# Hybrid attention and RG-LRU layer step with gated feed-forward network

A Trainium2 kernel in Tile, and a series of changes to it. Each change is traced through the code, then its result is given.

Much of the kernel is emitted by Python generators that a small clock model, `Sched`, resumes: `S.poll()` after each matmul of the weight products continues those whose time is at or below the modelled tensor time `S.now`. Weights stream through four `wr` buffers on SP, are split into high and low `F32R` parts in six `wh`/`wl` buffers, and each product is three matmuls accumulated in PSUM tiles of tags `"d"`, `"sc"`, `"pt"` and others. Activations live in 39 arena slots handed out first in, first out, and spill to DRAM scratch such as `d_h`. The first six feed-forward blocks are plain products, the remaining sixteen go in pairs through a seven-product scheme over halves of 272 columns, and the down projection then runs in three column chunks. Dependencies follow the order in which the code writes the instructions, so the moment at which a generator resumes decides which access comes first.

## The inputs

The reference program's inputs, by name, type and shape:

~~~text
x_prompt: float32 [1, 1024, 1024]
x_sample: float32 [1, 64, 1024]
c_prompt: float32 [1, 1024]
c_sample: float32 [1, 1024]
cache_k: float32 [1, 1, 128, 4, 64]
cache_v: float32 [1, 1, 128, 4, 64]
state_conv: float32 [1, 1, 3, 1280]
state_h: float32 [1, 1, 1280]
w_ada: float32 [1, 1024, 6144]
b_ada: float32 [1, 6144]
g_pre_mix: float32 [1, 1024]
g_post_mix: float32 [1, 1024]
w_in: float32 [1, 1024, 6144]
attn_sinks: float32 [1, 16]
w_conv: float32 [1, 4, 1280]
b_conv: float32 [1, 1280]
w_rg_a: float32 [1, 10, 128, 128]
b_rg_a: float32 [1, 1280]
w_rg_x: float32 [1, 10, 128, 128]
b_rg_x: float32 [1, 1280]
rg_lambda: float32 [1, 1280]
w_attn_o: float32 [1, 1024, 1024]
w_rnn_o: float32 [1, 1280, 1024]
w_out: float32 [1, 1024, 1024]
g_pre_ffn: float32 [1, 1024]
g_post_ffn: float32 [1, 1024]
w_ffn_gate: float32 [1, 1024, 2816]
w_ffn_up: float32 [1, 1024, 2816]
w_ffn_down: float32 [1, 2816, 1024]
~~~

## The kernel

This version passes the check below. Parts that the changes do not touch are left out, as marked.

~~~python
from contextlib import ExitStack
import heapq
import math
import numpy as np
import concourse.bass as bass
import concourse.tile as tile
from concourse import mybir
from concourse._compat import with_exitstack
F32 = mybir.dt.float32
F32R = mybir.dt.float32r
AF = mybir.ActivationFunctionType
OP = mybir.AluOpType
P = 128
D = 1024
TP = 1024
TS = 64
T = TP + TS
NH = 16
KV = 4
HD = 64
GRP = 4
DR = 1280
NB = 10
DFF = 2816
EPS = 1e-6
CH = [(0, 364), (364, 728), (728, 1088)]
SEGS = [[(0, 364, 0)], [(0, 364, 0)], [(0, 296, 0), (296, 360, 1)]]
SLOT = 1096
NSLOT = 39
XW = 1092
YCH = [(0, 416), (416, 832), (832, T)]
YSEG = [[(0, 416, 0)], [(0, 416, 0)], [(0, TP - 832, 0), (TP - 832, T - 832, 1)]]
NF = DFF // P
NPLAIN = 6
DNK = [(0, 4), (4, 8), (8, 12), (12, 16), (16, 20), (20, 22)]
HALF = 272
PAIRS = (0, 2 * HALF)
V_GPRE, V_GPOST, V_GPREF, V_GPOSTF = 0, 8, 16, 24
V_BADA = 32
V_WCONV = 80
V_BCONV = 120
V_BA = 130
V_BX = 140
V_LAM = 150
V_H0 = 160
V_CONV0 = 170
V_SINK = 200
NV = 216
_SETS = {AF.Exp: 0, AF.Tanh: 0, AF.Sigmoid: 1, AF.Sqrt: 2, AF.Gelu_apprx_tanh: 3, AF.Silu: 4}
class Sched:
# ... lines 51 to 61 left out
    def now(self):
        return self.t["pe"]
    def spawn(self, gen, at=0.0):
        done = [False]
        def run():
            yield from gen
            done[0] = True
        heapq.heappush(self.heap, (max(at, self.now), self.n, run()))
        self.n += 1
        return done
    def poll(self):
        while self.heap and self.heap[0][0] <= self.now:
            w, _, g = heapq.heappop(self.heap)
            try:
                nxt = next(g)
            except StopIteration:
                continue
            heapq.heappush(self.heap, (max(nxt, w + 1e-3), self.n, g))
            self.n += 1
    def idle_until(self, done):
        while not done[0]:
            assert self.heap, "nothing left that could finish"
            self.t["pe"] = max(self.now, self.heap[0][0])
            self.poll()
    def idle_all(self):
        while self.heap:
            self.t["pe"] = max(self.now, self.heap[0][0])
            self.poll()
    def acq(self, tag, n=1):
        fr = self.locks[tag]
        while len(fr) < n or sorted(fr)[n - 1] > self.now:
            yield self.now + 0.1 if len(fr) < n else max(sorted(fr)[n - 1], self.now + 0.02)
        fr.sort()
        del fr[:n]
    def rel(self, tag, t=None):
        self.locks[tag].append(self.now if t is None else t)
    def _n(self, ap):
        n = 1
        for s in ap.shape[1:]:
            n *= s
        return n
    def _fin(self, eng, cost, after):
        self.t[eng] = max(self.t[eng], after) + cost
        return self.t[eng] + self.slack
    def mm(self, out, w, x, start, stop, fp32=False, conc=1, part=False):
        self.nc.tensor.matmul(out, lhsT=w, rhs=x, start=start, stop=stop, skip_group_check=part)
        n = self._n(x)
        m = w.shape[-1]
        c = n * (4 if fp32 else 1) * self.col
        c = max(c, 0.107 if m > 64 else 0.06) / conc + 0.0025
        self.t["pe"] += c + (0.087 if self.fp32 and not fp32 else 0.0)
        self.fp32 = fp32
    def tr(self, out, in_, ident):
        self.nc.tensor.transpose(out, in_, ident)
        self.t["pe"] += 0.109
        self.fp32 = True
    def act(self, out, in_, func, after=0.0, bias=0.0, scale=1.0, accum_out=None):
        kw = {}
        c = self._n(out) / 1.2e3 + 0.1
        if accum_out is not None:
            kw["accum_out"] = accum_out
            c += 0.09
        if not isinstance(bias, float):
            c += 0.09
        if not isinstance(scale, float):
            c += 0.09
        st = _SETS.get(func)
        if st is not None and st != self.set:
            self.set = st
            c += 1.3
        self.nc.scalar.activation(out, in_, func, bias=bias, scale=scale, **kw)
        return self._fin("act", c, after)
    def tt(self, out, a, b, op, after=0.0):
        self.nc.vector.tensor_tensor(out, a, b, op=op)
        return self._fin("dve", self._n(out) / 0.96e3 + 0.07, after)
    def stt(self, out, a, s, b, op0, op1, after=0.0):
        self.nc.vector.scalar_tensor_tensor(out, in0=a, scalar=s, in1=b, op0=op0, op1=op1)
        return self._fin("dve", self._n(out) / 0.96e3 + 0.13, after)
    def ts(self, out, a, s1, s2, op0, op1=None, after=0.0):
        if op1 is None:
            self.nc.vector.tensor_scalar(out, a, s1, None, op0=op0)
        else:
            self.nc.vector.tensor_scalar(out, a, s1, s2, op0=op0, op1=op1)
        return self._fin("dve", self._n(out) / 1.9e3 + 0.07, after)
    def cp(self, out, a, after=0.0):
        self.nc.vector.tensor_copy(out, a)
        return self._fin("dve", self._n(out) / 0.96e3 + 0.07, after)
    def rcp(self, out, a, after=0.0):
        self.nc.vector.reciprocal(out, a)
        return self._fin("dve", self._n(out) * 8 / 0.96e3 + 0.07, after)
    def dma(self, eng, out, in_, after=0.0):
        eng.dma_start(out=out, in_=in_)
        b = 4 * self._n(in_) * in_.shape[0]
        self.t["dma"] = max(self.t["dma"], after, self.now) + b / 360e3
        return self.t["dma"] + 2.2
class Slot:
    def __init__(self, arena, i, t):
        self.arena, self.i, self.t = arena, i, t
    def __getitem__(self, k):
        return self.t[k]
    def free(self):
        assert self.i is not None
        self.arena.free.append(self.i)
        self.i = None
class _Flat:
    def __init__(self, s):
        self.s = s
        self.t = s.t.rearrange("p a b -> p (a b)")
    def __getitem__(self, k):
        return self.t[k]
    def free(self):
        self.s.free()
class Arena:
    def __init__(self, pool, n):
        self.pool, self.free, self.cnt, self.low = pool, list(range(n)), 0, n
    def get(self, name, dt=F32, shape=None):
        assert self.free, f"no slot left for {name}"
        i = self.free.pop(0)
        self.low = min(self.low, len(self.free))
        self.cnt += 1
        t = self.pool.tile([P] + (shape or [SLOT]), dt, name=f"{name}_{self.cnt}", tag=f"slot{i}")
        return Slot(self, i, t)
def f32(ap):
    return ap.bitcast(F32)
@with_exitstack
def hybrid_step(ctx: ExitStack, tc: tile.TileContext, io):
    nc = tc.nc
    S = Sched(nc)
    const = ctx.enter_context(tc.tile_pool(name="const", bufs=1))
    wpool = ctx.enter_context(tc.tile_pool(name="w", bufs=2))
    arena_pool = ctx.enter_context(tc.tile_pool(name="arena", bufs=1))
    dpool = ctx.enter_context(tc.tile_pool(name="scratch", bufs=1, space=bass.MemoryType.DRAM))
    psum = ctx.enter_context(tc.tile_pool(name="psum", bufs=1, space=bass.MemoryType.PSUM))
    ctx.enter_context(tc.manual_schedule())
    A = Arena(arena_pool, NSLOT)
    CAP = {"d": 3, "sc": 2, "pt": 1, "po": 1, "ms": 1}
# ... lines 198 to 200 left out
    def ps(tag, cols=512):
        cnt[0] += 1
        return psum.tile([P, cols], F32, name=f"ps_{tag}{cnt[0]}", tag=tag, bufs=CAP[tag])
    d_xr = dpool.tile([NB, P, SLOT], F32, name="d_xr")
    d_ao = dpool.tile([8, 2, P, T], F32, name="d_ao")
    d_ro = dpool.tile([NB, 2, P, T], F32, name="d_ro")
    d_ga = dpool.tile([16, P, T], F32, name="d_ga")
    d_x2 = dpool.tile([8, P, T], F32, name="d_x2")
    d_h = dpool.tile([NF, 2, P, T], F32, name="d_h")
    vec = const.tile([P, NV], F32, name="vec")
    cT = const.tile([P, 8, 2], F32, name="cT")
    cs = const.tile([P, 8, 32], F32, name="cs")
    ident = const.tile([P, P], F32, name="ident")
    ones = const.tile([P, P], F32, name="ones")
    one2 = const.tile([P, 2, 32], F32, name="one2")
    sel = const.tile([P, 4, P], F32, name="sel")
    vs = [A.get("vs", F32, [4, 256]) for _ in range(3)]
    distm = vs[2][:, 2, :]
    bias = [vs[2][:, 3, :], const.tile([P, 256], F32, name="bias1")]
    mod = const.tile([P, 48, 2], F32, name="mod")
    gsm = const.tile([P, 8, 2], F32, name="gsm")
    gsf = const.tile([P, 8, 2], F32, name="gsf")
    ggm = const.tile([P, 8, 2], F32, name="ggm")
    ggf = const.tile([P, 8, 2], F32, name="ggf")
    s8 = const.tile([P, NB], F32, name="s8")
    nsink = const.tile([P, NH], F32, name="nsink")
    epst = const.tile([P, 1], F32, name="epst")
    spt = const.tile([P, 4, NB], F32, name="spt")
    cst = const.tile([P, NB, 2, 3], F32, name="cst")
    hst = const.tile([P, NB, 2], F32, name="hst")
    stt_s = const.tile([P, 8, 8], F32, name="stt_s")
    SP, QP = nc.sync, nc.gpsimd
# ... lines 233 to 240 left out
    class Stream:
        RAW, LIVE = 4, 6
        def __init__(self):
            self.raws, self.items, self.raw, self.ready = [], [], [], []
            self.i_load = self.i_free = self.i_split = self.i_use = self.i_done = 0
            self.sizes = []
            self.sums = None
        def add(self, ap, k, n=P, keep=False):
            c = 512 // n
            cuts = {6: (0, 3, 6), 10: (0, 4, 7, 10)}.get(k) or [*range(0, k, c), k]
            self.sizes.append(len(cuts) - 1)
            for a, b in zip(cuts, cuts[1:]):
                self.items.append((None, len(self.raws), n, keep))
                self.raws.append(ap[:, a * n:b * n])
        def add_pair(self, top, low):
            r = len(self.raws)
            h = top.shape[-1] // 2
            self.raws += [top[:, 0:h], low[:, 0:h], top[:, h:2 * h], low[:, h:2 * h]]
            for kind in ("11", "s1", "s2", "12", "s3", "s4", "22"):
                self.sizes.append(1)
                self.items.append((kind, r, P, False))
        def load(self, upto=None):
            while self.i_load < (upto or len(self.raws)) and self.i_load - self.i_free < self.RAW:
                ap = self.raws[self.i_load]
                t = wpool.tile([P, 512], F32, name=f"wr{self.i_load}", tag="wr", bufs=self.RAW)
                m = ap.shape[-1]
                tm = S.dma(SP, t[:, 0:m], ap)
                self.raw.append((t, tm))
                self.i_load += 1
        def source(self, kind, r, m):
            if kind is None:
                t, tm = self.raw[r]
                return t[:, 0:m], tm, 1
            (a11, t0), (a21, t1), (a12, t2), (a22, t3) = self.raw[r:r + 4]
            a11, a21, a12, a22 = (x[:, 0:m] for x in (a11, a21, a12, a22))
            if self.sums is None:
                two = [A.get("ws", F32, [2, 512]) for _ in range(2)]
                self.sum_slots = two
                self.sums = [two[i // 2][:, i % 2, :] for i in range(4)]
            s1, s2, s3, s4 = (x[:, 0:m] for x in self.sums)
            if kind == "11":
                return a11, t0, 0
            if kind == "12":
                return a12, t2, 0
            if kind == "22":
                return a22, t3, 1
            if kind == "s1":
                return s1, S.tt(s1, a21, a22, OP.add, after=max(t1, t3)), 0
            if kind == "s2":
                return s2, S.tt(s2, s1, a11, OP.add), 0
# ... lines 291 to 293 left out
        def split(self):
            if self.i_split >= len(self.items) or self.i_split - self.i_done >= self.LIVE:
                return False
            kind, r, n, keep = self.items[self.i_split]
            if r + (0 if kind is None else 3) >= self.i_load:
                return False
            m = self.raws[r].shape[-1]
            t, tm, freed = self.source(kind, r, m)
# ... lines 302 to 304 left out
            else:
                h = wpool.tile([P, 512], F32R, name=f"wh{self.i_split}", tag="wh", bufs=self.LIVE)
                l = wpool.tile([P, 512], F32R, name=f"wl{self.i_split}", tag="wl", bufs=self.LIVE)
# ... lines 308 to 316 left out
        def use(self):
            n = self.sizes[self.i_use]
            self.i_use += 1
            r = []
            while self.i_split < n + self.taken:
                assert self.split()
            self.taken += n
            cnt = sum(self.raws[r].shape[-1] // nn for _, r, nn, _ in self.items[self.taken - n:self.taken])
            r = self.ready[:cnt]
            del self.ready[:cnt]
            return r
        taken = 0
        def done(self, n=None):
            if n is None:
                n = self.sizes[self.jobs_done]
                self.jobs_done += 1
            self.i_done += n
            if not self.busy:
                self.busy = True
                S.spawn(self.pump(), at=S.now + 0.2)
        jobs_done = 0
        busy = False
        def pump(self):
            self.busy = True
            while self.split():
                yield S.now + 0.6
            self.busy = False
    W = Stream()
    def wt(i):
        return io["w8"][i]
    W_K, W_Q, W_XR, W_YR, W_GA, W_GR, W_AO, W_OUT, W_GT, W_UP = 0, 2, 10, 20, 30, 38, 46, 54, 62, 84
# ... lines 348 to 353 left out
    gi = 0
    for j in range(NB):
        order_a3.append(("yr", j))
        while gi < (j + 1) * 16 // NB:
            order_a3.append(g16[gi])
            gi += 1
    base = {"q": W_Q, "xr": W_XR, "yr": W_YR, "ga": W_GA, "gr": W_GR}
    for h in range(2):
        for i in range(2):
            W.add(wt(W_K + i)[:, h * 512:(h + 1) * 512], 4)
    W.add(io["w_v"], 8, 256)
    for kind, j in order_a2 + order_a3:
        W.add(wt(base[kind] + j), 8)
    for m in range(8):
        W.add(wt(W_AO + m), 8)
    for m in range(8):
        W.add(io["w_ro"][m], 10)
    for c in range(3):
        for m in range(8):
            W.add(wt(W_OUT + m), 8)
    def down_order(c):
        if c == 0:
            yield from (((0, 1, 2), a, b) for a, b in DNK)
        for m in range(0 if c else 3, 8):
            yield from (((m,), a, b) for a, b in DNK)
    plain_jobs = [(0, (0,)), (1, (0,)), (0, (1,)), (1, (1,)), (2, (0, 1)), (3, (0, 1)), (0, (2,)), (1, (2,)), (2, (2,)),
                  (3, (2,))] + [(f, (0, 1, 2)) for f in range(4, NPLAIN)]
    for f, _ in plain_jobs:
        W.add(wt(W_GT + f), 8)
        W.add(wt(W_UP + f), 8)
    for q in range(NPLAIN // 2, NF // 2):
        for b in (W_GT, W_UP):
            W.add_pair(wt(b + 2 * q + 1), wt(b + 2 * q))
    for c in range(3):
        for ms, a, b in down_order(c):
            for m in ms:
                W.add(io["w_dn"][m][:, a * P:b * P], b - a)
    def dense(parts, xs, c0, c1, out=None, first=True, last=True):
        p = ps("d") if out is None else out
        n = c1 - c0
        prods = []
        for (wh, wl), (xh, xl) in zip(parts, xs, strict=True):
            prods += [(wh, xh[:, c0:c1]), (wl, xh[:, c0:c1]), (wh, xl[:, c0:c1])]
        for q, (w, x) in enumerate(prods):
            S.mm(p[:, 0:n], w, x, start=first and q == 0, stop=last and q == len(prods) - 1)
            S.poll()
        return p
    def dense_k(parts, xs, banks, used=None):
        for k, ((wh, wl), (xh, xl)) in enumerate(zip(parts, xs, strict=True)):
            for p, (c0, c1) in zip(banks, CH):
                for q, (w, x) in enumerate(((wh, xh), (wl, xh), (wh, xl))):
                    S.mm(p[:, 0:c1 - c0], w, x[:, c0:c1], start=k == 0 and q == 0, stop=k == len(xs) - 1 and q == 2)
                    S.poll()
            if used is not None:
                used(k)
    nc.gpsimd.iota(distm, pattern=[[-1, 256]], base=128, channel_multiplier=1,
                   allow_small_or_imprecise_dtypes=True)
    tmp0 = A.get("tmp0")
    jp = tmp0[:, 0:P]
    nc.gpsimd.iota(jp, pattern=[[1, P]], base=0, channel_multiplier=-1, allow_small_or_imprecise_dtypes=True)
    V = nc.vector
    V.memset(epst, EPS)
# ... lines 416 to 425 left out
    V.tensor_scalar(neg, distm, -1.0, None, op0=OP.mult)
    V.tensor_tensor(distm, distm, neg, op=OP.max)
    V.memset(distm[0:64, 192:256], 2.56e32)
    V.memset(distm[64:128, 0:64], 2.56e32)
# ... lines 430 to 455 left out
        def products():
            k, sq, f = pend.pop(0)
            for g in range(4):
                S.mm(st[32 * g:32 * g + 32, 0:n4], ones[:, 0:32], sq[:, g * n4:(g + 1) * n4], start=k < fold or k == 0,
                     stop=k == 7, fp32=True, conc=4)
# ... lines 461 to 499 left out
    def norm_rstd(st, n, nb):
        n4 = n // 4
        return rstd_of(st, n4, [nb[:, 0, i * 91:i * 91 + n4] for i in range(4)])
    def norm_bcast(rb, y, n):
        n4 = n // 4
        for g in range(4):
            S.mm(rb[:, g * n4:(g + 1) * n4], sel[:, g, :], y, start=True, stop=True, fp32=True)
    def make_u(items, gs, sh, after):
        pend = []
        def low():
            (xx, h, o, l), t = pend.pop(0)
            return S.stt(l, xx, h, f32(o), OP.add, OP.subtract, after=t)
# ... lines 512 to 540 left out
    def start_norm():
# ... lines 542 to 582 left out
        for g in range(4):
# ... lines 584 to 593 left out
            if g == 1:
                W.split()
                W.split()
    def parts(k, a, b, s):
        return x_slots[k][:, a:b], u[k][0][:, a:b], u[k][1][:, a:b], gsm[:, k, s:s + 1], mod[:, k, s:s + 1]
    def first_u():
# ... lines 600 to 706 left out
    halves = [slice(0, 64), slice(64, 128)]
    def put_k(i, p, hi, lo, after):
        for h, r in enumerate(halves):
            for q in range(2):
                f = S.act(hi[h][halves[q]], p[r], AF.Copy, after=after)
        for h, r in enumerate(halves):
            S.tt(lo[r], p[r], f32(hi[h][r]), OP.subtract, after=f)
    ckv = A.get("ckv", F32, [1024])
    kvo = A.get("kvo", F32, [1024])
    ck, cv = ckv[:, 0:256], ckv[:, 256:512]
    S.dma(QP, ck.rearrange("p (i t) -> p i t", i=2), io["ckT"].rearrange("i p t -> p i t"))
    t_ckv = S.dma(QP, cv, io["cv"])
    ko = kvo[:, 0:512].rearrange("p (i t) -> p i t", i=2)
    for c, (c0, c1) in enumerate(CH):
# ... lines 721 to 729 left out
    def ada_rest(q):
        acc = [A.get("adac") for _ in range(2)]
        sl = A.get("ada", F32, [2, 512])
        loads = {}
        def load(i):
            k, h = divmod(i, 2)
            loads[i] = S.dma(SP if q in (1, 2) else QP, sl[:, h, :], io["w_ada1"][k * P:(k + 1) * P, q * 1024 + h * 512:q * 1024 + (h + 1) * 512])
        load(0)
        load(1)
        for i in range(16):
            k, h = divmod(i, 2)
            yield loads[i]
            for s in range(2):
                while S.t["dve"] > S.now + 0.1:
                    yield max(S.now + 0.1, S.t["dve"])
                w, o, c = sl[:, h, :], acc[s][:, h * 512:(h + 1) * 512], cs[:, k, s:s + 1]
                if k:
                    f = S.stt(o, w, c, o, OP.mult, OP.add)
                else:
                    f = S.ts(o, w, c, None, OP.mult)
            if i < 14:
                load(i + 2)
        sl.free()
        yield f + 12.0
        yield from S.acq("ms")
        p = ps("ms")
        for s in range(2):
            for g in range(4):
                S.mm(p[32 * g:32 * g + 32, 0:256], one2[:, s, :], acc[s][:, g * 256:(g + 1) * 256], start=s == 0,
                     stop=s == 1, fp32=True, conc=4)
        tmp = acc[0]
        f = S.act(tmp[:, 0:256], p[:, 0:256], AF.Copy, after=S.now + 0.1)
        yield f
        for b in range(2):
            S.tr(p[:, 256 + b * P:256 + (b + 1) * P], tmp[:, b * P:(b + 1) * P], ident)
        v = p[:, 256:512].rearrange("p (b g s) -> p g b s", b=2, g=4)
        r = slice(16 + q * 8, 24 + q * 8)
        for s in range(2):
            f = S.tt(mod[:, r, s].rearrange("p (g b) -> p g b", g=4), v[:, :, :, s],
                     vec[:, V_BADA + r.start:V_BADA + r.stop].rearrange("p (g b) -> p g b", g=4), OP.add, after=S.now + 0.1)
        S.rel("ms", f)
        for sl in acc:
            sl.free()
        for s in range(2):
            if q == 0:
                S.tt(ggm[:, :, s], mod[:, r, s], vec[:, V_GPOST:V_GPOST + 8], OP.mult)
            if q == 2:
                S.stt(gsf[:, :, s], mod[:, r, s], 1.0, vec[:, V_GPREF:V_GPREF + 8], OP.add, OP.mult)
            if q == 3:
                S.tt(ggf[:, :, s], mod[:, r, s], vec[:, V_GPOSTF:V_GPOSTF + 8], OP.mult)
# ... lines 780 to 819 left out
    GAP = 2.4
    att = {"units": 0, "tr": 0, "ob": 0, "po": None}
    def heads(j):
        kvp = j // 4
        return [(2 * kvp) * GRP + j % 4, (2 * kvp + 1) * GRP + j % 4]
    def head_setup(j):
        for h in range(2):
            S.ts(bias[h], distm, slopes[heads(j)[h]], None, OP.mult)
    def run_pv():
        pv = att.pop("pv", None)
        if pv is not None:
            if pv[0] > S.now:
                yield pv[0]
            yield from pv[1]()
    def unit(j, t):
# ... lines 835 to 840 left out
        M = 64 if samp else 128
        N = 192 if samp else (256 if t else 128)
# ... lines 843 to 975 left out
    def evac(out, p):
        flip[0] += 1
        if flip[0] % 3 == 0:
            return S.cp(out, p, after=S.now + 0.1)
        return S.act(out, p, AF.Copy, after=S.now + 0.1)
# ... lines 981 to 1015 left out
    def rg_x(j):
        xb = A.get("rxb")
        rg_xs[j] = (xb, S.dma(SP, xb[:, :], d_xr[j], after=S.now))
# ... lines 1019 to 1097 left out
    def rglru():
# ... lines 1099 to 1107 left out
        running = []
        for j in range(NB):
            running.append(S.spawn(rg(j)))
            t0 = S.now
            while S.now < t0 + 21:
# ... lines 1113 to 1117 left out
        S.slack = 0.2
        S.dma(QP, io["o_h"], hst.rearrange("p j s -> p (j s)"), after=S.t["dve"])
    rg_done = S.spawn(rglru())
    part = []
    def ada_first():
        while not att_done[0] or len(A.free) < 14:
            yield S.now + 0.2
        yield from ada_rest(0)
    ada_done = [S.spawn(ada_first())]
    def ada_mid():
        while len(part) < 8 or not ro_done[0] or len(A.free) < 3:
            yield S.now + 0.2
        for q in (1, 2):
            yield from ada_rest(q)
    ada_done.append(S.spawn(ada_mid()))
    ao = []
    ga_s = {}
    def ga_load(i):
        s = A.get("gl")
        t = S.dma(QP, s[:, 0:T], d_ga[i])
        ga_s[i] = (s, t)
    def ao_load():
        while not (att_done[0] and rg_state["done"] >= NB - 2):
            yield S.now + 0.3
        for k in range(8):
            while len(A.free) < 2 + (3 if rg_done[0] else 12):
                yield S.now + 0.3
            a, b = A.get("aoh", F32R), A.get("aol", F32R)
            S.dma(SP, f32(a[:, 0:T]), d_ao[k, 0])
            S.dma(SP, f32(b[:, 0:T]), d_ao[k, 1])
            ao.append((a, b))
            if k == 5:
                ga_load(0)
            yield S.now + 1.0
    ao_done = S.spawn(ao_load())
    for kind, j in order_a3:
        w = W.use()
# ... lines 1155 to 1161 left out
        else:
            S.dma(QP, d_ga[j + (8 if kind == "gr" else 0)], s[:, 0:T], after=f)
            s.free()
    for a, b in u:
        a.free()
        b.free()
    S.idle_until(att_done)
    S.idle_until(ada_done[0])
    S.idle_until(ao_done)
    ro = []
    def ro_load():
        while not rg_done[0]:
            yield S.now + 0.3
        for k in range(NB):
            while len(A.free) < 12 - len(part):
                yield S.now + 0.3
            a, b = A.get("roh", F32R), A.get("rol", F32R)
            S.dma(QP, f32(a[:, 0:T]), d_ro[k, 0])
            S.dma(QP, f32(b[:, 0:T]), d_ro[k, 1])
            ro.append((a, b))
            yield S.now + 4.0
    ro_done = S.spawn(ro_load())
    for m in range(8):
        w = W.use()
        s, t = ga_s.pop(m)
        S.act(s[:, 0:T], s[:, 0:T], AF.Sigmoid, after=t)
        ga_load(m + 1)
        banks = None
        if m in (0, 7):
            banks = [ps("d") for _ in CH]
            dense_k(w, ao, banks, (lambda k: [t.free() for t in ao[k]]) if m else None)
        for c, (c0, c1) in enumerate(CH):
            p = banks[c] if banks else dense(w, ao, c0, c1)
            S.tt(s[:, c0:c1], p[:, 0:c1 - c0], s[:, c0:c1], OP.mult, after=S.now + 0.1)
        W.done()
        part.append(s)
    S.idle_until(rg_done)
    S.idle_until(ro_done)
    mg = [[(A.get("mgh", F32R, [3, 364]), A.get("mgl", F32R, [3, 364])) for _ in range(0 if c else 3)] for c in range(3)]
    def mg_ap(c, m, hl):
        return mg[c][m // 3][hl][:, m % 3, :]
    def split_part(m, c):
        c0, c1 = CH[c]
        n = c1 - c0
        f = S.act(mg_ap(c, m, 0)[:, 0:n], part[m][:, c0:c1], AF.Copy, after=S.t["dve"])
        S.tt(mg_ap(c, m, 1)[:, 0:n], part[m][:, c0:c1], f32(mg_ap(c, m, 0)[:, 0:n]), OP.subtract, after=f)
    for m in range(8):
        s, t = ga_s.pop(8 + m)
        S.act(s[:, 0:T], s[:, 0:T], AF.Sigmoid, after=t)
        if m < 7:
            ga_load(9 + m)
        w = W.use()
        banks = None
        if m == 0:
            banks = [ps("sc"), ps("sc"), ps("pt")]
            dense_k(w, ro, banks)
        for c, (c0, c1) in enumerate(CH):
            p = dense(w, ro, c0, c1) if m else banks[c]
            S.tt(s[:, c0:c1], p[:, 0:c1 - c0], s[:, c0:c1], OP.mult, after=S.now + 0.1)
            S.tt(part[m][:, c0:c1], part[m][:, c0:c1], s[:, c0:c1], OP.add)
            if c == 0:
                split_part(m, c)
        W.done()
        s.free()
    for a, b in ro:
        a.free()
        b.free()
# ... lines 1229 to 1231 left out
    def late_split():
        for c in (1, 2):
            for m in range(8):
                split_part(m, c)
                yield S.now + 0.8
            mg_ok[c] = True
        for m in range(8):
            part[m].free()
    mg_ok = {0: True}
    S.spawn(late_split())
    BATCH = 2
    FOLD = ((8, 8), (0, 0), (0, 8))
    u2 = []
    mix = {}
    def fin_chain(c):
# ... lines 1247 to 1250 left out
        def mx(m, a=0, b=None):
            return ms[m // 3][:, (m % 3) * 364 + a:(m % 3) * 364 + (n if b is None else b)]
# ... lines 1253 to 1255 left out
        def xload(m):
            xt[m] = S.dma(QP, xs[(m // 3) % 2][:, m % 3, 0:n], io["xT"][m * P:(m + 1) * P, c0:c1])
# ... lines 1258 to 1263 left out
        def mix_src():
            for m in range(8):
                while len(mix_t[c]) <= m:
                    yield None
                yield mx(m), mix_t[c][m]
# ... lines 1269 to 1297 left out
        yield from S.acq(tag2)
        rb = ps(tag2)
        norm_bcast(rb, y, n)
        t_rb = S.now + 0.1
        if not u2:
            u2.extend((A.get("u2h", F32R), A.get("u2l", F32R)) for _ in range(8))
        for m in range(0, 8, 4):
            f = make_u([(ms[q // 3], (q % 3) * 364, rb, u2[q], c, q) for q in range(m, m + 4)], gsf, mod[:, 24:32], t_rb)
            yield f - 1.5
        S.rel(tag2)
        for s in ms:
            s.free()
        nb.free()
        fin_ok[c] = True
    mix_t = {c: [] for c in range(3)}
    fin_ok = {}
    chains = []
    for d in ada_done:
        S.idle_until(d)
    for c, (c0, c1) in enumerate(CH):
        n = c1 - c0
        while c not in mg_ok:
            S.t["pe"] = max(S.now, S.heap[0][0])
            S.poll()
        mix[c] = [A.get("mix", F32, [3, 364]) for _ in range(3)]
        chains.append(S.spawn(fin_chain(c)))
        xs = [(mg_ap(c, m, 0), mg_ap(c, m, 1)) for m in range(8)]
        for m in range(8):
            w = W.use()
            p = dense(w, xs, 0, n)
            f = S.act(mix[c][m // 3][:, m % 3, 0:n], p[:, 0:n], AF.Copy, after=S.now + 0.1)
            mix_t[c].append(f)
# ... lines 1330 to 1335 left out
    def f_tile(f, cs_):
        wg = W.use()
        wu = W.use()
        for c in cs_:
            c0, c1 = CH[c]
            n = c1 - c0
            pg = dense(wg, u2, c0, c1)
            if c == cs_[-1]:
                W.done()
            st = A.get("hst", F32R, [3, 364])
            hi, lo = st[:, 0, 0:n], f32(st[:, 1, 0:n])
            S.act(lo, pg[:, 0:n], AF.Silu, after=S.now + 0.1)
            pu = dense(wu, u2, c0, c1)
            f2 = S.tt(lo, lo, pu[:, 0:n], OP.mult, after=S.now + 0.1)
            f3 = S.act(hi, lo, AF.Copy, after=f2)
            f4 = S.tt(lo, lo, f32(hi), OP.subtract, after=f3)
            S.dma(QP, d_h[f, :, :, c0:c1].rearrange("l p t -> p l t"), f32(st[:, 0:2, 0:n]), after=f4)
            st.free()
        W.done()
    right = {p: {} for p in range(2)}
    stored = []
    waiting = {}
    def right_factors(p):
        b0 = PAIRS[p]
        rec = A.get("rec", F32, [2, 2 * HALF])
        tf = A.get("tf", F32, [4, HALF])
        def calm():
            while S.t["dve"] > S.now + 0.3:
                yield max(S.now + 0.1, S.t["dve"] - 0.2)
        for i in range(4):
            while len(A.free) < 5:
                yield S.now + 0.5
            hi, lo = A.get("rh", F32R, [4, HALF]), A.get("rl", F32R, [4, HALF])
            yield from calm()
            for j, k in enumerate((i, i + 4)):
                S.tt(rec[:, j, :], f32(u2[k][0][:, b0:b0 + 2 * HALF]), f32(u2[k][1][:, b0:b0 + 2 * HALF]), OP.add)
            b11, b12, b21, b22 = (rec[:, j, h * HALF:(h + 1) * HALF] for j in range(2) for h in range(2))
            t1, t2, t3, t4 = (tf[:, j, :] for j in range(4))
            yield from calm()
            S.tt(t1, b11, b12, OP.subtract)
            S.stt(t2, t1, -1.0, b22, OP.mult, OP.subtract)
            S.tt(t3, b22, b12, OP.subtract)
            f = S.stt(t4, t2, -1.0, b21, OP.mult, OP.subtract)
            f = S.act(hi[:, :, :], tf[:, :, :], AF.Copy, after=f)
            yield f
            yield from calm()
            S.tt(lo[:, :, :], tf[:, :, :], f32(hi[:, :, :]), OP.subtract, after=f)
            right[p][i] = (hi, lo)
        rec.free()
        tf.free()
    def factor(p, i, name):
        b0 = PAIRS[p]
        if name[0] == "b":
            k = i + 4 * (name[1] == "2")
            h = int(name[2]) - 1
            return tuple(u2[k][l][:, b0 + h * HALF:b0 + (h + 1) * HALF] for l in range(2))
        j = int(name[1]) - 1
        return tuple(right[p][i][l][:, j, :] for l in range(2))
    STEPS = (("y", "b11"), ("z", "t1"), ("y", "t2"), ("x", "b21"), ("y", "t3"), ("z", "b22"), ("y", "t4"))
    def pair_product(read):
        banks = {}
        for step, (bank, name) in enumerate(STEPS):
            w = W.use()
            for p in range(2):
                first = (p, bank) not in banks
                if first:
                    banks[p, bank] = ps("d" if p == 0 else ("pt" if bank == "x" else "sc"))
                o = banks[p, bank]
                for i in range(4):
                    wh, wl = w[i]
                    xh, xl = factor(p, i, name)
                    for j, (l, r) in enumerate(((wh, xh), (wl, xh), (wh, xl))):
                        S.mm(o[:, 0:HALF], l, r, start=first and i == 0 and j == 0, stop=i == 3 and j == 2, part=True)
                        S.poll()
                read(p, step, o[:, 0:HALF])
            W.done()
    def gu_pair(q, g):
        hh = {}
        def partial(v, step, o):
            t = S.now + 0.1
            j = (2, 1, 3)[step]
            S.act(v[:, j, :], o, AF.Copy, after=t, scale=-1.0 if step == 1 else 1.0)
        def total(v, step, o):
            j, op = ((2, OP.add), (1, OP.subtract), (3, OP.add))[step - 3]
            return j, S.tt(v[:, j, :], v[:, j, :], o, op, after=S.now + 0.1)
        def gate(p, step, o):
            if step == 0 and p in waiting:
                waiting.pop(p)()
            if step < 3:
                partial(g[p], step, o)
            elif step < 6:
                j, f = total(g[p], step, o)
                if step == 5:
                    S.act(g[p][:, 1:4, :], g[p][:, 1:4, :], AF.Silu, after=f)
            else:
                S.act(g[p][:, 0, :], o, AF.Silu, after=S.now + 0.1, scale=-1.0)
        def up(p, step, o):
            if step == 0:
                hh[p] = A.get("hh", F32R, [4, HALF])
            v = f32(hh[p][:, :, :])
            if step < 3:
                partial(v, step, o)
            elif step < 6:
                j, f = total(v, step, o)
                S.tt(g[p][:, j, :], g[p][:, j, :], v[:, j, :], OP.mult)
            else:
                f = S.stt(g[p][:, 0, :], o, -1.0, g[p][:, 0, :], OP.mult, OP.mult, after=S.now + 0.1)
                f = S.act(hh[p][:, :, :], g[p][:, :, :], AF.Copy, after=f)
                S.spawn(out(p, hh[p], f), at=S.now + 0.3)
        def out(p, hi, f):
            finish = waiting[p] = lambda: store(p, hi, f)
            yield f
            if waiting.get(p) is finish:
                waiting.pop(p)
                finish()
        def store(p, hi, f):
            b0 = PAIRS[p]
            f2 = S.tt(g[p][:, :, :], g[p][:, :, :], f32(hi[:, :, :]), OP.subtract, after=f)
            for l, src, t in ((0, f32(hi[:, :, :]), f), (1, g[p][:, :, :], f2)):
                S.dma(QP, d_h[2 * q:2 * q + 2, l, :, b0:b0 + 2 * HALF].rearrange("f p t -> p f t"),
                      src.rearrange("p (f h) t -> p f (h t)", f=2), after=t)
            hi.free()
            stored.append(q)
        pair_product(gate)
        pair_product(up)
    PACE = (2.0, 2.0)
    POOL = ((), (1, 4, 7), (1, 4, 7))
    LATE = 1
    def y_chain(c):
        c0, c1 = YCH[c]
        n = c1 - c0
        n4 = n // 4
        last = c == len(YCH) - 1
        per = SLOT // n
        fo = f_out[c]
        nb = A.get("nb", F32, [2, 416])
        aux = A.get("aux", F32, [2, 416])
        xs = []
        xt = {}
        def yx(m):
            return xs[m // per][:, m % per, :]
        def x_load():
            for q in range(8 // per):
# ... lines 1479 to 1495 left out
        def gains(m):
            for a, b, s in YSEG[c]:
                v = fo(m)[:, a:b]
                S.act(v, v, AF.Copy, scale=ggf[:, m, s:s + 1])
# ... lines 1500 to 1534 left out
        for m in range(8):
            yield out[m]
            S.dma(SP, io["yT"][m * P:(m + 1) * P, c0:c1], yx(m), after=out[m])
        for s in (nb, aux, *xs, *f_slots[c]):
            s.free()
    f_t = {c: [] for c in range(len(YCH))}
    f_out, f_slots = {}, {}
    y_done = []
    for n, (f, cs_) in enumerate(plain_jobs):
        for c in cs_:
            S.idle_until(chains[c])
        f_tile(f, cs_)
        if n == 5:
            factors = S.spawn(right_factors(0))
    def second_factors():
        while not factors[0]:
            yield S.now + 0.2
        yield from right_factors(1)
    S.idle_until(S.spawn(second_factors()))
    g = [A.get("g", F32, [4, HALF]) for _ in range(2)]
    for q in range(NPLAIN // 2, NF // 2):
        gu_pair(q, g)
    ops = {}
    op_slots = {}
    RESERVE = 10
    def op_load():
        for c, (c0, c1) in enumerate(YCH):
            n = c1 - c0
            per = SLOT // n
            for i in range(0, NF, per):
                m = min(per, NF - i)
                sl = []
                while stored.count((i + m - 1) // 2) < 2 and i + m > NPLAIN:
                    yield S.now + 0.2
                for l in range(2):
                    while len(A.free) < (1 if c == 0 else RESERVE + 1):
                        yield S.now + 0.3
                    s = A.get("ho", F32R, [per, n])
                    S.dma(QP, f32(s[:, 0:m, :]), d_h[i:i + m, l, :, c0:c1].rearrange("k p t -> p k t"))
                    sl.append(s)
                for k in range(m):
                    ops[c, i + k] = (sl[0][:, k, :], sl[1][:, k, :])
                op_slots[c, i + m - 1] = sl
    for s in (*(s for pair in u2 for s in pair), *(s for p in range(2) for pair in right[p].values() for s in pair), *g,
              *W.sum_slots):
        s.free()
    S.spawn(op_load())
    def operand(c, k):
        while (c, k) not in ops:
            S.t["pe"] = max(S.now, S.heap[0][0])
            S.poll()
        return ops[c, k]
    def down(p, w, c, k0, k1, last):
        n = YCH[c][1] - YCH[c][0]
        for k in range(k0, k1):
            wh, wl = w[k - k0]
            xh, xl = operand(c, k)
            for j, (l, r) in enumerate(((wh, xh), (wl, xh), (wh, xl))):
                S.mm(p[:, 0:n], l, r, start=k == 0 and j == 0, stop=k == NF - 1 and j == 2)
                S.poll()
            if last and (c, k) in op_slots:
                for s in op_slots.pop((c, k)):
                    s.free()
    def begin_out(c):
        n = YCH[c][1] - YCH[c][0]
        per = SLOT // n
        sl = f_slots[c] = [A.get("fo", F32, [per, n]) for _ in range(8 // per)]
        f_out[c] = lambda m: sl[m // per][:, m % per, :]
    ada_last = S.spawn(ada_rest(3))
    for c in range(3):
        n = YCH[c][1] - YCH[c][0]
        begin_out(c)
        banks = {}
        for ms, a, b in down_order(c):
            for m in ms:
                if a == 0:
                    banks[m] = ps("d")
                down(banks[m], W.use(), c, a, b, m == 7)
                W.done()
                if b == NF:
                    f_t[c].append(evac(f_out[c](m), banks[m][:, 0:n]))
            if b == NF and len(f_t[c]) in (1, 3) and len(y_done) == c:
                S.idle_until(ada_last)
                y_done.append(S.spawn(y_chain(c)))
    S.idle_all()
_SHAPES = {"yT": (D, T), "o_k": (2, P, 256), "o_vp": (P, 256), "o_vs": (P, 256), "o_conv": (P, NB * 6),
           "o_h": (P, NB * 2)}
def _layout(inp):
    g = {k: np.asarray(v) for k, v in inp.items()}
    a = {}
    a["xT"] = np.concatenate([g["x_prompt"][0], g["x_sample"][0]], axis=0).T
    a["cT"] = np.stack([g["c_prompt"][0], g["c_sample"][0]], axis=-1).reshape(8, P, 2).transpose(1, 0, 2)
    cols = lambda v: v.reshape(-1, P).T
    conv0 = g["state_conv"][0, 0].reshape(3, NB, P).transpose(2, 1, 0).reshape(P, 3 * NB)
    a["vec"] = np.concatenate(
        [cols(g["g_pre_mix"][0]), cols(g["g_post_mix"][0]), cols(g["g_pre_ffn"][0]), cols(g["g_post_ffn"][0]),
# ... lines 1631 to 1634 left out
    a["w_ada0"] = wa[:, 0:2048].reshape(8, P, 2, 4, 256).transpose(3, 1, 0, 2, 4).reshape(4, P, 4096)
    a["w_ada1"] = wa[:, 2048:]
    w_in = g["w_in"][0]
    qperm = np.concatenate([np.arange(h * HD, (h + 1) * HD) for j in range(8)
                            for h in ((2 * (j // 4)) * GRP + j % 4, (2 * (j // 4) + 1) * GRP + j % 4)])
    def tiles(w):
        k, n = w.shape
        return w.reshape(k // P, P, n // P, P).transpose(2, 1, 0, 3).reshape(n // P, P, k)
# ... lines 1643 to 1653 left out
def kernel(**inputs):
# ... lines 1655 to 1659 left out
    for name, a in arrays.items():
        io[name] = nc.dram_tensor(name, a.shape, mybir.dt.from_np(a.dtype), kind="ExternalInput").ap()
    for name, shape in _SHAPES.items():
        io[name] = nc.dram_tensor(name, shape, F32, kind="ExternalOutput").ap()
# ... lines 1664 to 1675 left out
~~~

## The check

Each version is built for the chip and then run in the instruction-level simulator with its race detector on. The run must end, and the outputs must be finite and agree with the reference within bounds. A version can fail by a data race (a PSUM bank conflict among them), a semaphore race, a deadlock, NaN or inf, wrong values, a read of memory that it has not written, or a refusal by the build. The simulator fills memory that was never written with NaN and refuses most reads of bytes that still belong to an earlier tile. Tile gives a tile its slot at its first write; tiles of one tag take their slots in the order in which the code first writes them, while other ready work may be reordered; a deadlock over slots is found when the kernel is built.

## Change 1, to the kernel above

~~~diff
--- before.py
+++ after.py
@@ -402,7 +402,7 @@
         for k, ((wh, wl), (xh, xl)) in enumerate(zip(parts, xs, strict=True)):
             for p, (c0, c1) in zip(banks, CH):
                 for q, (w, x) in enumerate(((wh, xh), (wl, xh), (wh, xl))):
-                    S.mm(p[:, 0:c1 - c0], w, x[:, c0:c1], start=k == 0 and q == 0, stop=k == len(xs) - 1 and q == 2)
+                    S.mm(p[:, 0:c1 - c0], w, x[:, c0:c1], start=k == 0 and q == 0, stop=k == len(parts) - 1 and q == 2)
                     S.poll()
             if used is not None:
                 used(k)
@@ -733,7 +733,7 @@
         loads = {}
         def load(i):
             k, h = divmod(i, 2)
-            loads[i] = S.dma(SP if q in (1, 2) else QP, sl[:, h, :], io["w_ada1"][k * P:(k + 1) * P, q * 1024 + h * 512:q * 1024 + (h + 1) * 512])
+            loads[i] = S.dma(SP if q else QP, sl[:, h, :], io["w_ada1"][k * P:(k + 1) * P, q * 1024 + h * 512:q * 1024 + (h + 1) * 512])
         load(0)
         load(1)
         for i in range(16):
~~~

The change takes the `stop` condition in `dense_k` from `len(parts)` instead of `len(xs)`, and issues the weight loads of `ada_rest(3)` from `SP` instead of `QP`. Two things are to be checked: whether `len(parts)` equals `len(xs)` at every call of `dense_k`, and whether the `sl` loads can wait in order on `SP` among the `wr` loads without forming a cycle.

`dense_k` iterates `zip(parts, xs, strict=True)`, which raises when the two lengths differ, so a call that completes has equal lengths. The printed calls agree: a `W_AO` job gives 8 parts against 8 pairs in `ao`, and a `w_ro` job, cut at 0, 4, 7 and 10, gives 10 against `NB = 10` pairs in `ro`. The `stop` flag therefore falls on the same matmul of each bank.

`q` runs over 0 to 3, and `SP if q` differs from `SP if q in (1, 2)` only at 3, the round started as `ada_last`. It issues 16 loads on SP. `load(i + 2)` refills half `h` of `sl` after the two vector operations that read that half have been written, and a `wr` load is issued only while `self.i_load - self.i_free < self.RAW`. Every wait of these two kinds of load thus points at an instruction earlier in the code, and a circle would need one that points later.

The same `w_ada1` tensor is already loaded from SP by rounds 1 and 2. `S.idle_until(ada_last)` still stands before `y_chain` is spawned, so `ggf` is written ahead of its readers.

Verdict: it passes the check.

Result: the version passed the check.

## Change 2, to the kernel above

This one passes the check and is taken as given; a later change starts from it.

~~~diff
--- before.py
+++ after.py
@@ -1383,6 +1383,11 @@
             right[p][i] = (hi, lo)
         rec.free()
         tf.free()
+    def all_factors():
+        for p in range(2):
+            while not chains[p + 1][0]:
+                yield S.now + 0.3
+            yield from right_factors(p)
     def factor(p, i, name):
         b0 = PAIRS[p]
         if name[0] == "b":
~~~

## Change 3, on top of change 2

This one passes the check and is taken as given; a later change starts from it.

~~~diff
--- before.py
+++ after.py
@@ -274,9 +274,8 @@
             (a11, t0), (a21, t1), (a12, t2), (a22, t3) = self.raw[r:r + 4]
             a11, a21, a12, a22 = (x[:, 0:m] for x in (a11, a21, a12, a22))
             if self.sums is None:
-                two = [A.get("ws", F32, [2, 512]) for _ in range(2)]
-                self.sum_slots = two
-                self.sums = [two[i // 2][:, i % 2, :] for i in range(4)]
+                self.sum_slot = A.get("ws", F32, [2, 512])
+                self.sums = [self.sum_slot[:, i, :] for i in (0, 1, 0, 1)]
             s1, s2, s3, s4 = (x[:, 0:m] for x in self.sums)
             if kind == "11":
                 return a11, t0, 0
@@ -733,7 +732,7 @@
         loads = {}
         def load(i):
             k, h = divmod(i, 2)
-            loads[i] = S.dma(SP if q in (1, 2) else QP, sl[:, h, :], io["w_ada1"][k * P:(k + 1) * P, q * 1024 + h * 512:q * 1024 + (h + 1) * 512])
+            loads[i] = S.dma(SP if q else QP, sl[:, h, :], io["w_ada1"][k * P:(k + 1) * P, q * 1024 + h * 512:q * 1024 + (h + 1) * 512])
         load(0)
         load(1)
         for i in range(16):
@@ -1125,9 +1124,9 @@
         yield from ada_rest(0)
     ada_done = [S.spawn(ada_first())]
     def ada_mid():
-        while len(part) < 8 or not ro_done[0] or len(A.free) < 3:
-            yield S.now + 0.2
-        for q in (1, 2):
+        for q in (1, 2, 3):
+            while len(part) < 2 or len(A.free) < (8 if q == 1 else 3):
+                yield S.now + 0.2
             yield from ada_rest(q)
     ada_done.append(S.spawn(ada_mid()))
     ao = []
@@ -1455,11 +1454,13 @@
                 finish()
         def store(p, hi, f):
             b0 = PAIRS[p]
-            f2 = S.tt(g[p][:, :, :], g[p][:, :, :], f32(hi[:, :, :]), OP.subtract, after=f)
-            for l, src, t in ((0, f32(hi[:, :, :]), f), (1, g[p][:, :, :], f2)):
+            lo = A.get("hl", F32, [4, HALF])
+            f2 = S.tt(lo[:, :, :], g[p][:, :, :], f32(hi[:, :, :]), OP.subtract, after=f)
+            for l, src, t in ((0, f32(hi[:, :, :]), f), (1, lo[:, :, :], f2)):
                 S.dma(QP, d_h[2 * q:2 * q + 2, l, :, b0:b0 + 2 * HALF].rearrange("f p t -> p f t"),
                       src.rearrange("p (f h) t -> p f (h t)", f=2), after=t)
             hi.free()
+            lo.free()
             stored.append(q)
         pair_product(gate)
         pair_product(up)
@@ -1549,13 +1550,9 @@
         for c in cs_:
             S.idle_until(chains[c])
         f_tile(f, cs_)
-        if n == 5:
-            factors = S.spawn(right_factors(0))
-    def second_factors():
-        while not factors[0]:
-            yield S.now + 0.2
-        yield from right_factors(1)
-    S.idle_until(S.spawn(second_factors()))
+        if n == 0:
+            factors = S.spawn(all_factors())
+    S.idle_until(factors)
     g = [A.get("g", F32, [4, HALF]) for _ in range(2)]
     for q in range(NPLAIN // 2, NF // 2):
         gu_pair(q, g)
@@ -1581,7 +1578,7 @@
                     ops[c, i + k] = (sl[0][:, k, :], sl[1][:, k, :])
                 op_slots[c, i + m - 1] = sl
     for s in (*(s for pair in u2 for s in pair), *(s for p in range(2) for pair in right[p].values() for s in pair), *g,
-              *W.sum_slots):
+              W.sum_slot):
         s.free()
     S.spawn(op_load())
     def operand(c, k):
@@ -1605,7 +1602,6 @@
         per = SLOT // n
         sl = f_slots[c] = [A.get("fo", F32, [per, n]) for _ in range(8 // per)]
         f_out[c] = lambda m: sl[m // per][:, m % per, :]
-    ada_last = S.spawn(ada_rest(3))
     for c in range(3):
         n = YCH[c][1] - YCH[c][0]
         begin_out(c)
@@ -1613,13 +1609,12 @@
         for ms, a, b in down_order(c):
             for m in ms:
                 if a == 0:
-                    banks[m] = ps("d")
+                    banks[m] = ps("d" if len(ms) == 1 or m < 3 else ("pt" if m == 5 else "sc"))
                 down(banks[m], W.use(), c, a, b, m == 7)
                 W.done()
                 if b == NF:
                     f_t[c].append(evac(f_out[c](m), banks[m][:, 0:n]))
-            if b == NF and len(f_t[c]) in (1, 3) and len(y_done) == c:
-                S.idle_until(ada_last)
+            if b == NF and len(y_done) == c:
                 y_done.append(S.spawn(y_chain(c)))
     S.idle_all()
 _SHAPES = {"yT": (D, T), "o_k": (2, P, 256), "o_vp": (P, 256), "o_vs": (P, 256), "o_conv": (P, NB * 6),
~~~

## Change 4, on top of change 3

~~~diff
--- before.py
+++ after.py
@@ -372,8 +372,8 @@
             W.add(wt(W_OUT + m), 8)
     def down_order(c):
         if c == 0:
-            yield from (((0, 1, 2), a, b) for a, b in DNK)
-        for m in range(0 if c else 3, 8):
+            yield from ((tuple(range(6)), a, b) for a, b in DNK)
+        for m in range(0 if c else 6, 8):
             yield from (((m,), a, b) for a, b in DNK)
     plain_jobs = [(0, (0,)), (1, (0,)), (0, (1,)), (1, (1,)), (2, (0, 1)), (3, (0, 1)), (0, (2,)), (1, (2,)), (2, (2,)),
                   (3, (2,))] + [(f, (0, 1, 2)) for f in range(4, NPLAIN)]
~~~

The change makes `down_order` run the first six output blocks of chunk 0 together, where it ran three. Two things are to be checked: whether tags `"d"`, `"sc"` and `"pt"` provide six accumulators that stay open together with no other tile needing those buffers meanwhile, and whether `W.add` and `W.use` take the `w_dn` pieces in the same order.

In the version it starts from, `banks[m]` takes `"d"` when `len(ms) == 1 or m < 3`, `"pt"` for `m == 5` and `"sc"` otherwise. A group of six therefore asks for three `"d"`, two `"sc"` and one `"pt"`, exactly what `CAP` gives. Each tile is 512 fp32 columns, one bank. The Trainium skill's PSUM page says that a first matmul clears written-bits only in its own bank, so six open sums do not disturb one another.

The earlier holders of these buffers are the products of `pair_product`, whose last reads stand earlier in the code. `y_chain(0)` is spawned after the inner loop over `ms`, when `b == NF` and all six `evac` calls have been issued. Blocks 6 and 7 form groups of one and use `"d"` again, and `ada_rest` needs only `"ms"`.

`W.add` and the consuming loop both walk `down_order(c)` and then `ms`. Each piece has 4 or 2 blocks, which is one raw tile and one item, so each `W.use()` gets the piece that was added for it. Chunk 0 has 36 pieces in the group and 12 after it, 48 in all.

Verdict: it passes the check.

Result: the version passed the check.

## Change 5, to the kernel above

~~~diff
--- before.py
+++ after.py
@@ -373,8 +373,8 @@
             W.add(wt(W_OUT + m), 8)
     def down_order(c):
         if c == 0:
-            yield from (((0, 1, 2), a, b) for a, b in DNK)
-        for m in range(0 if c else 3, 8):
+            yield from ((tuple(range(6)), a, b) for a, b in DNK)
+        for m in range(0 if c else 6, 8):
             yield from (((m,), a, b) for a, b in DNK)
     plain_jobs = [(0, (0,)), (1, (0,)), (0, (1,)), (1, (1,)), (2, (0, 1)), (3, (0, 1)), (0, (2,)), (1, (2,)), (2, (2,)),
                   (3, (2,))] + [(f, (0, 1, 2)) for f in range(4, NPLAIN)]
~~~

The change makes `down_order` run the first six output blocks of chunk 0 together instead of three, leaving the loop that consumes it as it was. Two things are to be checked: whether tag `"d"` has a buffer for every accumulator in `banks` that is open at once, and whether `len(f_t[c]) in (1, 3)` is still met so that `y_chain` is spawned for every chunk.

`CAP` gives tag `"d"` three buffers, and the loop runs `banks[m] = ps("d")` for every `m` at `a == 0`. The first group is now `(0, 1, 2, 3, 4, 5)` with piece `(0, 4)`. Blocks 0, 1 and 2 take all three buffers, and none is finished: each has five more pieces to add, and `evac` runs only when `b == NF`.

The first matmul of block 3 waits for a `"d"` buffer. The buffer of block 0 is released by its `evac`, which needs matmuls that the code writes after block 3's. The kernel opens `tc.manual_schedule()`, which keeps the matmuls in the order in which the code writes them, so those stay behind the waiting one and the circle closes with three held and a fourth wanted. Upstream, the six `wh` tiles wait for their matmuls, the next split waits for a `wh`, and the four `wr` tiles wait for splits. The build stops there.

There is a second fault. After the group `len(f_t[0])` is 6, then 7 and 8, never 1 or 3, so no `y_chain` is spawned, and `len(y_done) == c` fails for later chunks too. The deadlock is met first, because it stops the build.

Verdict: it deadlocks.

Result: the version deadlocked.

~~~text
DeadlockException: Deadlock detected!
Tile ps_d698_16753 (needed by I-16754, InstMatmult from kernel.py::107) is waiting for a slot of tag 'd' of pool 'psum' (bufs=3); all of that tag's slots are held by ps_d695_16641, ps_d696_16715, ps_d697_16734.
Tile wh353_16775 (needed by I-16777, InstActivation from kernel.py::132) is waiting for a slot of tag 'wh' of pool 'w' (bufs=6); all of that tag's slots are held by wh347_16571, wh348_16605, wh349_16689, wh350_16718, wh351_16737, wh352_16756.
Tile wr309_16779 (needed by I-16780, InstDMACopy from kernel.py::153) is waiting for a slot of tag 'wr' of pool 'w' (bufs=4); all of that tag's slots are held by wr305_16693, wr306_16722, wr307_16741, wr308_16760.
If the tiles on a line above must be live at the same time, raise bufs= for their tag or give some of them another tag.
[cut]
~~~
